# A change to a kernel

A Trainium2 kernel in Tile. Each change is traced through the code before it is run; then its result is given, and at the end why.

## The inputs

From the reference program:

~~~python
D_MODEL = 1024
BATCH = 1
SEQ = 512
DEPTH = 1
CHUNK = 64
EPS = 1e-6
HG_HEADS = 4
HG_DK = 128
HG_DV = 128
HG_WIDTH = HG_HEADS * HG_DK
HG_VWIDTH = HG_HEADS * HG_DV
DN_HEADS = 4
DN_DK = 128
DN_DV = 128
DN_KW = DN_HEADS * DN_DK
DN_VW = DN_HEADS * DN_DV
CONV_W = 4
D_FF = -(-8 * D_MODEL // (3 * 256)) * 256
IN_SIZES = (HG_WIDTH, HG_WIDTH, HG_VWIDTH, HG_VWIDTH,
            DN_KW, DN_KW, DN_VW,
            DN_VW, DN_HEADS, DN_HEADS,
            D_MODEL, D_MODEL)
IN_WIDTH = sum(IN_SIZES)
IN_SPLITS = tuple(int(s) for s in np.cumsum(IN_SIZES)[:-1])
kernel_name = "hgrn2_gdn_parallel_hybrid"
_drawn_inputs = setup_inputs
def setup_inputs(seed: int = 0) -> dict:
    key = jax.random.key(seed)
    ks = jax.random.split(key, 20)
    f32 = jnp.float32
    def nrm(k, shape, scale):
        return jax.random.normal(k, shape, f32) * scale
    def gain(k, n):
        return 1.0 + 0.02 * jax.random.normal(k, (DEPTH, n), f32)
    dt = jnp.exp(jax.random.uniform(ks[6], (DEPTH, DN_HEADS), f32, np.log(1e-3), np.log(1e-1)))
    return {
        "x": jax.random.normal(ks[0], (BATCH, SEQ, D_MODEL), f32),
        "hg_lower_bounds": nrm(ks[1], (DEPTH, HG_WIDTH), 0.1),
        "pre_mix_w": gain(ks[2], D_MODEL),
        "w_in": nrm(ks[3], (DEPTH, D_MODEL, IN_WIDTH), D_MODEL ** -0.5),
        "hg_norm_w": gain(ks[4], HG_DV),
        "conv_w": nrm(ks[5], (DEPTH, CONV_W, 2 * DN_KW + DN_VW), CONV_W ** -0.5),
        "dn_a_log": jnp.log(jax.random.uniform(ks[7], (DEPTH, DN_HEADS), f32, 1.0, 16.0)),
        "dn_dt_bias": dt + jnp.log(-jnp.expm1(-dt)),
        "dn_norm_w": gain(ks[8], DN_DV),
        "w_o_hg": nrm(ks[9], (DEPTH, HG_VWIDTH, D_MODEL), HG_VWIDTH ** -0.5),
        "w_o_dn": nrm(ks[10], (DEPTH, DN_VW, D_MODEL), DN_VW ** -0.5),
        "w_out": nrm(ks[11], (DEPTH, D_MODEL, D_MODEL), D_MODEL ** -0.5),
        "post_mix_w": gain(ks[12], D_MODEL),
        "pre_ffn_w": gain(ks[13], D_MODEL),
        "w_gate_up": nrm(ks[14], (DEPTH, D_MODEL, 2 * D_FF), D_MODEL ** -0.5),
        "w_down": nrm(ks[15], (DEPTH, D_FF, D_MODEL), D_FF ** -0.5),
        "post_ffn_w": gain(ks[16], D_MODEL),
    }
def setup_inputs(seed=0):
    import zlib
    import numpy as np
    out = dict(_drawn_inputs(seed))
    spreads = {}
    factors = {'hg_norm_w': 4.676,
     'dn_norm_w': 4.992,
     'post_mix_w': 3.503,
     'pre_ffn_w': 3.299,
     'post_ffn_w': 4.946}
    for name, (base, spread) in spreads.items():
        noise = np.random.default_rng([zlib.crc32(name.encode()), seed]).standard_normal(out[name].shape)
        drawn = base * np.exp(spread * noise) if base else spread * noise
        out[name] = __import__('jax').numpy.asarray(drawn.astype(out[name].dtype))
    for name, factor in factors.items():
        out[name] = (out[name] * factor).astype(out[name].dtype)
    return out
~~~

## The kernel

This version passes the check below. Parts that the changes do not touch are left out, as marked.

~~~python
import math
from contextlib import ExitStack, nullcontext
import numpy as np
import concourse.bass as bass
import concourse.tile as tile
from concourse import mybir
F32 = mybir.dt.float32
F32R = mybir.dt.float32r
BF16 = mybir.dt.bfloat16
U32 = mybir.dt.uint32
AF = mybir.ActivationFunctionType
ALU = mybir.AluOpType
P = 128
S = 512
D = 1024
KD = D // P
NC_ = S // P
NH = 4
DFF = 2816
NF = DFF // P
EPS = 1e-6
NEG = -30000.0
HG_LEVELS = (64, 32, 16, 8, 4, 2, 1)
HG_MASKS = (16, 8, 4, 2, 1)
OFF = dict(hg_q=0, hg_f=512, hg_i=1024, hg_g=1536, dn_q=2048, dn_k=2560, dn_v=3072,
           dn_g=3584, dn_ab=4096, m_a=4104, m_b=5128)
ORDER = ["dn_k", "dn_q", "hg_f", "dn_v", "hg_q", "dn_g", "hg_g", "m_b0", "m_b1", "m_a0", "m_a1"]
def _cols(name):
    if name in ("m_a0", "m_b0"):
        return OFF[name[:3]]
    if name in ("m_a1", "m_b1"):
        return OFF[name[:3]] + 512
    return OFF[name]
class K:
    def __init__(self, ctx, nc, tc, I, out):
        self.nc, self.tc, self.I, self.out = nc, tc, I, out
        e = ctx.enter_context
        self.cp = e(tc.tile_pool(name="cp", bufs=1))
        self.wp = e(tc.tile_pool(name="wp", bufs=1))
        self.bp = e(tc.tile_pool(name="bp", bufs=1))
        self.tp = e(tc.tile_pool(name="tp", bufs=1))
        self.dp = e(tc.tile_pool(name="dp", bufs=1, space=bass.MemoryType.DRAM))
        self.ps = e(tc.tile_pool(name="ps", bufs=1, space=bass.MemoryType.PSUM))
        self.n = self.ncol = self.nraw = 0
        self.log = {}
    def name(self, s):
        self.n += 1
        return f"{s}_{self.n}"
    def slot(self, i, shape, dt=F32):
        return self.bp.tile(shape, dt, tag=f"s{i}", name=self.name(f"s{i}"), bufs=1)
    def dct(self, shape=(P, NH, P), dt=F32):
        return self.tp.tile(list(shape), dt, tag="dct", name=self.name("dct"), bufs=9)
    def hct(self, shape=(P, NH, P), dt=F32):
        return self.tp.tile(list(shape), dt, tag="hct", name=self.name("hct"), bufs=7)
    def st(self):
        return self.tp.tile([P, NH, P], F32, tag="st", name=self.name("st"), bufs=3)
    def sm(self, shape, bufs=1):
        nm = self.name("sm")
        return self.cp.tile(shape, F32, tag=nm, name=nm, bufs=1)
    def col(self):
        if self.ncol % 16 == 0:
            self.cols = self.sm([P, 16])
        self.ncol += 1
        return self.cols[:, (self.ncol - 1) % 16:(self.ncol - 1) % 16 + 1]
    def bank(self, tag, bufs, shape):
        return self.ps.tile(list(shape), F32, tag=tag, name=self.name(tag), bufs=bufs)
    def mm_ps(self, shape=(P, 512)):
        return self.bank("mm", 3, shape)
    def dps(self, shape=(P, NH, P)):
        return self.bank("dps", 3, shape)
    def hps(self, shape=(P, NH, P)):
        return self.bank("hps", 2, shape)
    def wload(self, src, shape):
        nc = self.nc
        n = shape[1] * shape[2]
        with self.tc.high_priority():
            raw = self.wp.tile([P, 1040], F32, tag="raw", name=self.name("raw"), bufs=2)
            hi = self.wp.tile([P, 1040], F32R, tag="whi", name=self.name("whi"), bufs=3)
            lo = self.wp.tile([P, 1040], F32R, tag="wlo", name=self.name("wlo"), bufs=3)
            nc.sync.dma_start(out=raw[:, :n], in_=src)
            nc.scalar.copy(hi[:, :n], raw[:, :n])
            nc.vector.tensor_tensor(out=lo[:, :n], in0=raw[:, :n], in1=hi[:, :n].bitcast(F32),
                                    op=ALU.subtract)
        r = lambda t: t[:, :n].rearrange("p (a b) -> p a b", a=shape[1])
        return r(hi), r(lo)
    def mm3(self, ps, lh, ll, rh, rl, start, stop):
        mm = self.nc.tensor.matmul
        return [mm(ps, lh, rh, start=start, stop=False), mm(ps, lh, rl, start=False, stop=False),
                mm(ps, ll, rh, start=False, stop=stop)]
    def split(self, hi, lo, src, eng=None):
        self.nc.scalar.copy(hi, src)
        self.tt(lo, src, hi.bitcast(F32), ALU.subtract, eng)
    def dense_in(self, name, evac, x=None, fts=range(4)):
        xh, xl = x or (self.xhi, self.xlo)
        for ft in fts:
            wh, wl = self.wload(self.I["w_in_a"][ORDER.index(name) * 4 + ft], (P, KD, P))
            ps = self.mm_ps()
            for k in range(KD):
                for m in self.mm3(ps, wh[:, k, :], wl[:, k, :], xh[k // 4][:, k % 4, :], xl[k // 4][:, k % 4, :],
                                  k == 0, k == KD - 1):
                    self.log.setdefault(name, []).append(m)
            with self.tc.high_priority():
                evac(ft, ps)
        return m
    def sigmoid(self, out, in_, tmp=None):
        a = self.nc.scalar.activation
        t = tmp if tmp is not None else out
        a(t, in_, AF.Exp, scale=-1.0)
        a(t, t, AF.Ln, bias=self.one)
        a(out, t, AF.Exp, scale=-1.0)
    def tt(self, out, a, b, op, eng=None):
        (eng or self.nc.vector).tensor_tensor(out=out, in0=a, in1=b, op=op)
    def stt(self, out, a, s, b, op0, op1):
        self.nc.vector.scalar_tensor_tensor(out=out, in0=a, scalar=s, in1=b, op0=op0, op1=op1)
    def consts(self):
        nc, I = self.nc, self.I
        nc.scalar.preload_act_table_set("natural_log_exp_and_others")
        self.onesr = self.cp.tile([P, P], F32R, name="onesr")
        self.first = nc.vector.memset(self.onesr.bitcast(F32), 1.0)
        self.one = self.cp.tile([P, 1], F32, name="one")
        nc.vector.memset(self.one, 1.0)
        self.eps = self.cp.tile([P, 1], F32, name="eps")
        nc.vector.memset(self.eps, EPS)
        self.lnqs = self.cp.tile([P, 1], F32, name="lnqs")
        nc.vector.memset(self.lnqs, -0.5 * math.log(128.0))
        self.pmw = self.cp.tile([P, KD], F32, name="pmw")
        nc.gpsimd.dma_start(out=self.pmw, in_=I["pre_mix_w"])
        ncm = 3 + len(HG_MASKS)
        self.cm = self.cp.tile([P, ncm, P], F32, name="cm")
        self.ident, self.triu, self.negm = (self.cm[:, i, :] for i in range(3))
        self.hgm = {h: self.cm[:, 3 + i, :] for i, h in enumerate(HG_MASKS)}
        self.cw = self.cp.tile([P, 12, 4], F32, name="cw")
        self.hnw = self.cp.tile([P, 1], F32, name="hnw")
        self.dnw = self.cp.tile([P, 1], F32, name="dnw")
        self.albc = self.cp.tile([P, 2, 4], F32, name="albc")
        self.lbraw = self.cp.tile([P, 4], F32, name="lbraw")
    def load_consts(self):
        nc, I = self.nc, self.I
        nc.sync.dma_start(out=self.cm[:, 1:], in_=I["cmat"][:, 1:])
        nc.gpsimd.dma_start(out=self.cw, in_=I["conv_w"])
        nc.gpsimd.dma_start(out=self.hnw, in_=I["hg_norm_w"])
        nc.gpsimd.dma_start(out=self.dnw, in_=I["dn_norm_w"])
        nc.gpsimd.dma_start(out=self.lbraw, in_=I["hg_lower_bounds"])
        nc.gpsimd.dma_start(out=self.albc[:, 0, :], in_=I["dn_a_log"].partition_broadcast(P))
        nc.gpsimd.dma_start(out=self.albc[:, 1, :], in_=I["dn_dt_bias"].partition_broadcast(P))
    def start(self):
        nc, I = self.nc, self.I
        V, A = nc.vector, nc.scalar
# ... lines 149 to 156 left out
        for k in range(KD):
# ... lines 158 to 160 left out
            if k % 2 == 0:
                raw, hi, lo = (self.wp.tile([P, 1040], F32 if t == "raw" else F32R, tag=t, name=self.name(t), bufs=n)
# ... lines 163 to 182 left out
        A.activation(self.rstd, self.ssq, AF.Ln, scale=1.0 / D, bias=self.eps)
        A.activation(self.rstd, self.rstd, AF.Exp, scale=-0.5)
# ... lines 185 to 213 left out
    def normalise(self):
        self.xhi = [self.slot(i, [P, 4, S], F32R) for i in range(2)]
        self.xlo = [self.slot(2 + i, [P, 4, S], F32R) for i in range(2)]
        for k in range(KD):
            g, j = k // 4, k % 4
            x, h, pw = self.xr[g][:, j, :], self.xhi[g][:, j, :], self.pmw[:, k:k + 1]
            self.tt(x, x, self.rbc, ALU.mult, self.nc.gpsimd)
            self.nc.scalar.activation(h, x, AF.Copy, scale=pw)
            self.stt(self.xlo[g][:, j, :], x, pw, h.bitcast(F32), ALU.mult, ALU.subtract)
    def small_hg(self):
        nc = self.nc
        V, A = nc.vector, nc.scalar
# ... lines 226 to 242 left out
        A.activation(self.ln1m, lb, AF.Ln, scale=-1.0, bias=self.one)
        self.tt(self.dAB, self.ln1m, self.lnlb, ALU.subtract)
    def gates(self):
        nc = self.nc
        V, A = nc.vector, nc.scalar
# ... lines 248 to 254 left out
        A.activation(e, e, AF.Ln, bias=self.one)
# ... lines 256 to 264 left out
        A.activation(ea, ea, AF.Ln, bias=self.one)
# ... lines 266 to 270 left out
        self.tt(self.Gm, self.Gm, lnb.rearrange("p c h -> p (c h)"), ALU.subtract)
        gp = self.dps((16, P))
        nc.tensor.matmul(gp, g, self.triu, start=True, stop=True)
        gs = self.sm([16, P])
        A.copy(gs, gp)
        gd = self.dp.tile([16 * P], F32, name="gd")
        nc.gpsimd.dma_start(out=gd.rearrange("(a b) -> a b", a=16), in_=gs)
        self.gb = self.slot(8, [P, NC_, NH, P])
        self.gdma = nc.gpsimd.dma_start(out=self.gb.rearrange("p c h t -> p (c h t)"), in_=gd.partition_broadcast(P))
    def gates_late(self):
        V, A = self.nc.vector, self.nc.scalar
        self.gl = self.sm([P, NC_, 4])
        V.tensor_copy(self.gl, self.gb[:, :, :, P - 1])
        self.egl = self.sm([P, NC_, 4])
        A.activation(self.egl, self.gl, AF.Exp)
        self.kdw = self.sm([P, NC_, 4])
        self.tt(self.kdw, self.gl, self.Gm.rearrange("p (c h) -> p c h", c=NC_), ALU.subtract)
        A.activation(self.kdw, self.kdw, AF.Exp)
    def conv_evac(self, y, base, scale=None):
        def f(h, ps):
            if scale is not None:
                t = self.dct((P, 512))
                self.tt(t, ps, scale, ALU.mult)
                ps = t
            w = lambda j: self.cw[:, base + h, j:j + 1]
            self.nc.scalar.activation(y[:, h, :], ps, AF.Copy, scale=w(3))
            for s in (1, 2, 3):
                self.stt(y[:, h, s:], ps[:, :S - s], w(3 - s), y[:, h, s:], ALU.mult, ALU.add)
        return f
    def silu(self, y):
        for h in range(0, NH, 2):
            t = self.dct((P, 512)), self.dct((P, 512))
            for i in range(2):
                self.sigmoid(t[i], y[:, h + i, :])
                self.tt(y[:, h + i, :], y[:, h + i, :], t[i], ALU.mult)
    def colsum(self, sq, ct, ps, n=512, after=None):
        hi, lo = ct((P, n), F32R), ct((P, n), F32R)
        self.split(hi, lo, sq)
        ps = ps((P, n))
        with self.tc.issue_after(after.ins) if after else nullcontext():
            self.nc.tensor.matmul(ps, self.onesr, hi, start=True, stop=False)
            self.nc.tensor.matmul(ps, self.onesr, lo, start=False, stop=True)
        return ps
    def l2(self, y, qscale, after):
        nc = self.nc
        A = nc.scalar
        for h in range(NH):
            t = self.dct((P, 512))
            A.activation(t, y[:, h, :], AF.Square)
            ps = self.colsum(t, self.dct, self.dps, after=after[h])
            A.activation(t, ps, AF.Ln, bias=self.eps)
            if qscale:
                A.activation(t, t, AF.Exp, scale=-0.5, bias=self.lnqs)
            else:
                A.activation(t, t, AF.Exp, scale=-0.5)
            self.tt(y[:, h, :], y[:, h, :], t, ALU.mult)
    def dn_scratch(self):
        nc = self.nc
        z = self.dct((P, P))
        with self.tc.issue_after(self.gdma.ins):
            nc.gpsimd.memset(z, 0.0)
        t3 = [self.dp.tile([NC_ * NH, P + 1, P], F32, name=f"scr{i}") for i in range(3)]
        self.full = [t[:, :P, :].rearrange("h j i -> j h i") for t in t3]
        self.blk = lambda i, d, m, n, s=1: bass.AP(t3[i].tensor, t3[i].offset + d,
                                                   [[32 * P + 32, 4 * NC_ * NH], [s * P, m], [1, n]])
        nc.gpsimd.dma_start(out=self.full[2], in_=z.unsqueeze(1).to_broadcast([P, NC_ * NH, P]))
    def dn_decay(self, c):
        lm = self.dct()
        gmb = self.Gm[:, c * 4:c * 4 + 4].unsqueeze(2).to_broadcast([P, NH, P])
        self.tt(lm, self.gb[:, c], gmb, ALU.subtract)
        self.stt(lm, lm, 0.0, self.negm.unsqueeze(1).to_broadcast([P, NH, P]), ALU.min, ALU.add)
        self.nc.scalar.activation(lm, lm, AF.Exp)
        return lm
    def dn_early(self):
        nc = self.nc
        self.B = self.slot(9, [P, NC_, NH, P])
        self.U = self.slot(10, [P, NC_, NH, P])
        w = self.slot(15, [P, 2048])
        Bb = w[:, :1024].rearrange("p (i j) -> p i j", i=32)
        for c in range(NC_):
            self.dn_kk(c)
            if c % 2:
                hs = slice(c * NH - NH, c * NH + NH)
                nc.gpsimd.dma_start(out=self.full[0][:, hs], in_=self.B[:, c - 1:c + 1].rearrange("p c h t -> p (c h) t"))
        for i in range(2):
            nc.gpsimd.dma_start(out=Bb[i * 64:i * 64 + 64], in_=self.blk(0, 0, 32, 32))
        with self.tc.high_priority():
            self.dn_sub(Bb, w[:, 1024:1536].rearrange("p (i j) -> p i j", i=32), w[:, 1536:])
    def dn_kk(self, c):
        nc = self.nc
        cs = slice(c * P, c * P + P)
        lm = self.dn_decay(c)
        ps = self.dps()
        for h in range(NH):
            nc.tensor.matmul(ps[:, h, :], self.kT[:, h, cs], self.kT[:, h, cs], start=True, stop=True)
        self.tt(self.B[:, c], ps, lm, ALU.mult)
    def dn_sub(self, Bb, R, tmp):
        nc = self.nc
        V = nc.vector
        with self.tc.issue_after(self.first.ins):
            V.memset(R, 0.0)
        for i in range(2):
# ... lines 373 to 385 left out
    def dn_inv(self, between):
        nc = self.nc
        A, T = nc.scalar, nc.tensor
        CS = range(NC_)
        B, U = ([x[:, c] for c in CS] for x in (self.B, self.U))
        T0 = self.slot(14, [P, NC_, NH, P])
        Tm = [T0[:, c] for c in CS]
        between = iter(between)
        now = self.tc.high_priority
        def products(*lst):
            with now(), self.tc.issue_after(next(between).ins):
                for o, l, r in lst:
                    T.matmul(o, l, r, start=True, stop=True)
        halves = [(slice(i, i + 32), slice(i + 32, i + 64)) for i in (0, 64)]
        for L, _ in halves:
            nc.gpsimd.dma_start(out=T0[L, :, :, L].rearrange("p c h t -> p (c h) t"), in_=self.full[1][L, :, L])
        for c in (0, 2):
            hs = slice(c * NH, c * NH + 2 * NH)
            nc.gpsimd.dma_start(out=self.U[:, c:c + 2].rearrange("p c h t -> p (c h) t"), in_=self.full[2][:, hs])
        P1 = []
        for c in CS:
            ps = self.dps()
            P1.append(self.dct())
            for L, H in halves:
                products(*((ps[H, h, :32], B[c][L, h, H], Tm[c][L, h, L]) for h in range(NH)))
                with now():
                    A.copy(P1[c][H, :, :32].rearrange("p h (q e) -> p h e q", e=2),
                           ps[H, :, :32].rearrange("p h (e q) -> p h e q", e=2))
        for c in CS:
            ps = self.dps()
            for L, H in halves:
                products(*((ps[L, h, :32], P1[c][H, h, :32], U[c][H, h, H]) for h in range(NH)))
                with now():
                    A.mul(U[c][L, :, H], ps[L, :, :32], -1.0)
        for c in CS:
            ps = self.dps()
            with now(), self.tc.issue_after(next(between).ins):
                for h in range(NH):
                    T.transpose(ps[:64, h, :64], U[c][:64, h, :64], self.ident[:64, :64])
            Tm[c] = self.dct()
            with now():
                A.copy(Tm[c][:64, :, :64], ps[:64, :, :64])
        H = slice(64, P)
        L = slice(0, 64)
        P1 = []
        for c in CS:
            ps = self.dps()
            products(*((ps[H, h, L], B[c][L, h, H], Tm[c][L, h, L]) for h in range(NH)))
            P1.append(self.dct())
            with now():
                A.copy(P1[c][H, :, L], ps[H, :, L])
        for c in CS:
            ps = self.dps()
            products(*((ps[L, h, L], P1[c][H, h, L], U[c][H, h, H]) for h in range(NH)))
            with now():
                A.mul(U[c][L, :, H], ps[L, :, L], -1.0)
    def dn_prep(self, c):
        nc = self.nc
        A, T = nc.scalar, nc.tensor
        cs = slice(c * P, c * P + P)
        lm = self.dn_decay(c)
        ps = self.dps()
        for h in range(NH):
            T.matmul(ps[:, h, :], self.kT[:, h, cs], self.qT[:, h, cs], start=True, stop=True)
        self.tt(self.B[:, c], ps, lm, ALU.mult)
        ps = self.dps()
        for h in range(NH):
            T.transpose(ps[:, h, :], self.kT[:, h, cs], self.ident)
        eg = self.gb[:, c]
        A.activation(eg, eg, AF.Exp)
        self.stt(self.kT[:, :, cs], self.kT[:, :, cs], -1.0, eg, ALU.mult, ALU.mult)
        self.tt(self.qT[:, :, cs], self.qT[:, :, cs], eg, ALU.mult)
        self.tt(self.gb[:, c], ps, self.kdw[:, c, :].unsqueeze(2).to_broadcast([P, NH, P]), ALU.mult)
    def dn_step(self, c):
        nc = self.nc
        V, A, T = nc.vector, nc.scalar, nc.tensor
        cs = slice(c * P, c * P + P)
        ps = self.dps()
# ... lines 464 to 468 left out
        Y = self.dct()
        A.copy(Y, ps)
        ps = self.dps()
# ... lines 472 to 481 left out
        if c < NC_ - 1:
# ... lines 483 to 486 left out
            if c:
                for h in range(NH):
                    self.stt(Sn[:, h, :], self.Sd[:, h, :], self.egl[:, c, h:h + 1], ps[:, h, :],
                             ALU.mult, ALU.add)
            else:
                V.tensor_copy(Sn, ps)
            self.Sd = Sn
        return self.head_norm(c, o, self.gdn, self.odn, self.dct, self.dps)
    def head_norm(self, c, o, gate, dst, ct, ps):
        nc = self.nc
        A = nc.scalar
        cs = slice(c * P, c * P + P)
        r = ct((P, 512))
        A.activation(r, o.rearrange("p h t -> p (h t)"), AF.Square)
        og = ct()
        self.tt(og, o, gate[:, :, cs], ALU.mult)
        yield
        sp = self.colsum(r, ct, ps)
        A.activation(r, sp, AF.Ln, scale=1.0 / P, bias=self.eps)
        A.activation(r, r, AF.Exp, scale=-0.5)
        self.tt(og, og, r.rearrange("p (h t) -> p h t", h=NH), ALU.mult)
        hi, lo = dst
        self.split(hi[:, :, cs], lo[:, :, cs], og)
    def hg_prep(self):
        nc = self.nc
        V, A = nc.vector, nc.scalar
        f = self.hf
        self.hk = self.slot(13, [P, NC_, NH, P])
        for c in range(NC_):
            fc, kc = f[:, c], self.hk[:, c]
            e = self.hct()
            A.activation(e, fc, AF.Abs)
            A.activation(e, e, AF.Exp, scale=-1.0)
            A.activation(e, e, AF.Ln, bias=self.one)
            self.stt(kc, fc, 0.0, e, ALU.max, ALU.add)
            self.stt(fc, fc, 0.0, e, ALU.min, ALU.subtract)
            z = self.hct()
            for h in range(NH):
                A.activation(kc[:, h, :], kc[:, h, :], AF.Exp, scale=-1.0, bias=self.ln1m[:, h:h + 1])
                A.activation(z[:, h, :], fc[:, h, :], AF.Abs, bias=self.dAB[:, h:h + 1])
                V.tensor_scalar(out=fc[:, h, :], in0=fc[:, h, :], scalar1=self.ln1m[:, h:h + 1],
                                scalar2=self.lnlb[:, h:h + 1], op0=ALU.add, op1=ALU.max)
            A.activation(z, z, AF.Exp, scale=-1.0)
            A.activation(z, z, AF.Ln, bias=self.one)
            self.tt(z, z, fc, ALU.add)
            for h in range(NH):
                V.tensor_tensor_scan(out=fc[:, h, :], data0=self.onesr.bitcast(F32), data1=z[:, h, :], initial=0.0,
                                     op0=ALU.mult, op1=ALU.add)
    def hg_attn(self, c, out):
        nc = self.nc
        V, A, T = nc.vector, nc.scalar, nc.tensor
        b, k, q = self.hf[:, c], self.hk[:, c], self.hq[:, c]
        AT = self.hct()
        out.append(AT)
        pr = self.hct()
        self.tt(pr, k, q, ALU.mult, nc.gpsimd)
        ps = self.colsum(pr.rearrange("p h t -> p (h t)"), self.hct, self.hps)
        self.tt(AT, ps.rearrange("p (h t) -> p h t", h=NH), self.ident.unsqueeze(1).to_broadcast([P, NH, P]), ALU.mult)
        v = lambda x: x.rearrange("p h (n two) -> p h n two", two=2)
        bv, qv, kv, av = v(b), v(q), v(k), v(AT)
        E = self.hct((P, NH, 64))
        self.tt(E, bv[:, :, :, 1], bv[:, :, :, 0], ALU.subtract, nc.gpsimd)
        A.activation(E, E, AF.Exp)
        self.tt(E, E, qv[:, :, :, 1], ALU.mult)
        self.tt(E, E, kv[:, :, :, 0], ALU.mult)
        ps = self.colsum(E.rearrange("p h n -> p (h n)"), self.hct, self.hps, 256)
        V.copy_predicated(av[:, :, :, 1], self.hgm[1].rearrange("p (n two) -> p n two", two=2)[:, :, 1].bitcast(U32)
                          .unsqueeze(1).to_broadcast([P, NH, 64]), ps.rearrange("p (h n) -> p h n", h=NH))
        yield
        for lev in HG_LEVELS[:-1]:
            v = lambda x: x.rearrange("p h (n two t) -> p (h n) two t", two=2, t=lev)
            n = NH * P // (2 * lev)
            E = self.hct()
            Ev, bv, qv, kv = v(E), v(b), v(q), v(k)
            ref = bv[:, :, 0, lev - 1:lev].to_broadcast([P, n, lev])
            self.tt(Ev[:, :, 1, :], bv[:, :, 1, :], ref, ALU.subtract, nc.gpsimd)
            self.tt(Ev[:, :, 0, :], ref, bv[:, :, 0, :], ALU.subtract, nc.gpsimd)
            A.activation(E, E, AF.Exp)
            self.tt(Ev[:, :, 1, :], Ev[:, :, 1, :], qv[:, :, 1, :], ALU.mult)
            self.tt(Ev[:, :, 0, :], Ev[:, :, 0, :], kv[:, :, 0, :], ALU.mult)
            ps = self.hps()
            if lev >= 32:
                for i in range(0, P, 2 * lev):
                    for h in range(NH):
                        T.matmul(ps[i:i + lev, h, :lev], E[:, h, i:i + lev], E[:, h, i + lev:i + 2 * lev],
                                 start=True, stop=True)
                    A.copy(AT[i:i + lev, :, i + lev:i + 2 * lev], ps[i:i + lev, :, :lev])
                yield
                continue
            for h in range(NH):
                T.matmul(ps[:, h, :], E[:, h, :], E[:, h, :], start=True, stop=True)
            V.copy_predicated(AT, self.hgm[lev].bitcast(U32).unsqueeze(1).to_broadcast([P, NH, P]), ps)
            yield
    def hg_step(self, c, AT):
        nc = self.nc
        V, A, T = nc.vector, nc.scalar, nc.tensor
        b, k, q = self.hf[:, c], self.hk[:, c], self.hq[:, c]
        vv = lambda h: self.vhg[:, c, h * P:h * P + P]
        o = self.hps()
        for h in range(NH):
            T.matmul(o[:, h, :], vv(h), AT[:, h, :], start=(h == 0), stop=(c == 0), skip_group_check=True)
        if c < NC_ - 1:
            kd = self.hct()
            self.tt(kd, b[:, :, P - 1:P].to_broadcast([P, NH, P]), b, ALU.subtract, nc.gpsimd)
            A.activation(kd, kd, AF.Exp)
            self.tt(kd, kd, k, ALU.mult)
            ps = self.hps()
            for h in range(NH):
                T.transpose(ps[:, h, :], kd[:, h, :], self.ident)
            kt = self.hct()
            A.copy(kt, ps)
            ps = self.hps()
            for h in range(NH):
                T.matmul(ps[:, h, :], kt[:, h, :], vv(h), start=True, stop=True)
        A.activation(b, b, AF.Exp)
        if c:
            self.tt(q, q, b, ALU.mult)
            for h in range(NH):
                T.matmul(o[:, h, :], self.Sh[:, h, :], q[:, h, :], start=False, stop=True, skip_group_check=True)
        if c < NC_ - 1:
            Sn = self.st()
            if c:
                for h in range(NH):
                    self.stt(Sn[:, h, :], self.Sh[:, h, :], b[:, h, P - 1:P], ps[:, h, :],
                             ALU.mult, ALU.add)
            else:
                V.tensor_copy(Sn, ps)
            self.Sh = Sn
        return self.head_norm(c, o, self.ghg, self.ohg, self.hct, self.hps)
    def gate_evac(self, g, w):
        def f(h, ps):
            t = g[:, h, :]
            self.sigmoid(t, ps)
            self.stt(t, ps, w, t, ALU.mult, ALU.mult)
        return f
    def mixers(self):
        nc = self.nc
        V, A = nc.vector, nc.scalar
        cm = lambda t: (lambda h, ps: A.copy(t[:, :, h, :], ps.rearrange("p (c t) -> p c t", c=NC_)))
        run = lambda g: [None for _ in g]
        self.kT = self.slot(11, [P, NH, S])
        self.dense_in("dn_k", self.conv_evac(self.kT, 4, self.rbc), self.u)
        self.normalise()
        with self.tc.issue_after(self.lasta.ins), self.tc.issue_after(self.lastv.ins):
            self.gates()
            self.small_hg()
        self.dn_scratch()
        self.silu(self.kT)
        self.hf = self.slot(6, [P, NC_, NH, P])
        self.dense_in("hg_f", cm(self.hf), fts=range(2))
        self.l2(self.kT, False, [self.log["hg_f"][i] for i in (30, 34, 38, 42)])
        self.dn_early()
        self.dense_in("hg_f", cm(self.hf), fts=range(2, 4))
        self.gates_late()
        self.qT = self.slot(12, [P, NH, S])
        self.dense_in("dn_q", self.conv_evac(self.qT, 0))
        self.silu(self.qT)
        self.vT = self.slot(7, [P, NH, S])
        self.dense_in("dn_v", self.conv_evac(self.vT, 8))
        self.l2(self.qT, True, [self.log["dn_v"][i] for i in (38, 50, 62, 74)])
        self.gdn = self.slot(5, [P, NH, S])
        self.dense_in("dn_g", self.gate_evac(self.gdn, self.dnw))
        early, eg = {}, {}
        def qe(i, ps):
            early[i] = self.hct((P, 512))
            A.copy(early[i], ps)
        def gge(i, ps):
            eg[i] = self.hct((P, 512))
            self.sigmoid(eg[i], ps)
            self.stt(eg[i], ps, self.hnw, eg[i], ALU.mult, ALU.mult)
        self.hg_prep()
        self.silu(self.vT)
        self.dense_in("hg_q", qe)
        self.dense_in("hg_g", gge, fts=range(2))
        self.dn_inv((self.log["hg_q"] + self.log["hg_g"])[43::3])
        for c in range(NC_):
            self.dn_prep(c)
        self.odn = [self.slot(14 + i, [P, NH, S], F32R) for i in range(2)]
        prev = None
        for c in range(NC_):
            n = self.dn_step(c)
            next(n)
            if prev:
                run(prev)
            prev = n
        run(prev)
        early_b = self.dp.tile([4, P, S], F32, name="early_b")
        def gate_out(ft, ps):
            t = self.hct((P, 512))
            self.sigmoid(t, ps)
            nc.gpsimd.dma_start(out=early_b[ft], in_=t)
        self.dense_in("m_b0", gate_out)
        self.hq = self.slot(11, [P, NC_, NH, P])
        self.ghg = self.slot(12, [P, NH, S])
        for i in range(4):
            nc.gpsimd.tensor_copy(self.hq[:, :, i, :], early[i].rearrange("p (c t) -> p c t", c=NC_))
        for i in range(2):
            nc.gpsimd.tensor_copy(self.ghg[:, i, :], eg[i])
        at = []
        run(self.hg_attn(0, at))
        self.dense_in("hg_g", self.gate_evac(self.ghg, self.hnw), fts=range(2, 4))
        self.ohg = [self.slot(7 + i, [P, NH, S], F32R) for i in range(2)]
        for c in range(NC_):
            nxt = self.hg_attn(c + 1, at) if c + 1 < NC_ else iter(())
            for _ in range(3):
                next(nxt, None)
            n = self.hg_step(c, at[c])
            next(n)
            run(nxt)
            run(n)
        self.mb = [self.slot(9 + i, [P, NH, S]) for i in range(2)]
        nc.gpsimd.dma_start(out=self.mb[0], in_=early_b.rearrange("f p t -> p f t"))
        def y_dn(ft, ps):
            y = self.mb[ft // 4][:, ft % 4, :]
            if ft < 4:
                self.tt(y, ps, y, ALU.mult)
            else:
                A.copy(y, ps)
        self.y_proj(0, self.odn, y_dn)
        def gate_b(ft, ps):
            self.sigmoid(ps, ps)
            y = self.mb[1][:, ft, :]
            self.tt(y, ps, y, ALU.mult)
        self.dense_in("m_b1", gate_b)
        self.ma = [self.slot((6, 13)[i], [P, NH, S]) for i in range(2)]
        for i in range(2):
            self.dense_in(f"m_a{i}", lambda ft, ps: self.sigmoid(self.ma[i][:, ft, :], ps))
    def y_proj(self, m, o, evac):
        for ch in range(4):
            wh, wl = self.wload(self.I["w_o"][m, ch], (P, 4, 256))
            for f2 in range(2):
                sl = slice(f2 * P, f2 * P + P)
                ps = self.mm_ps()
                for k in range(4):
                    self.mm3(ps, wh[:, k, sl], wl[:, k, sl], o[0][:, k, :], o[1][:, k, :], k == 0, k == 3)
                evac(ch * 2 + f2, ps)
    def y_hg(self, ft, ps):
        t = self.ma[ft // 4][:, ft % 4, :]
        self.tt(t, ps, t, ALU.mult)
        self.tt(t, t, self.mb[ft // 4][:, ft % 4, :], ALU.add)
        self.split(self.mhi[ft // 4][:, ft % 4, :], self.mlo[ft // 4][:, ft % 4, :], t)
    def merge(self):
        self.mhi = [self.slot(i, [P, 4, S], F32R) for i in range(2)]
        self.mlo = [self.slot(2 + i, [P, 4, S], F32R) for i in range(2)]
        self.y_proj(1, self.ohg, self.y_hg)
    def rstd_of(self, parts, n):
        A = self.nc.scalar
        r, bias = self.col(), self.eps
        if len(parts) == 2:
            bias = self.col()
            self.nc.vector.tensor_scalar(out=bias, in0=parts[0], scalar1=1.0 / n, scalar2=EPS, op0=ALU.mult, op1=ALU.add)
        A.activation(r, parts[-1], AF.Ln, scale=1.0 / n, bias=bias)
        A.activation(r, r, AF.Exp, scale=-0.5)
        return r
    def out_proj(self):
        nc = self.nc
        A, T = nc.scalar, nc.tensor
# ... lines 744 to 749 left out
        W = []
# ... lines 751 to 768 left out
        def mms(c, ps, nh, ks):
            ts = slice(c * P, c * P + P)
            for k in ks:
                wh, wl = (w[:, k % 2, :] for w in W[nh * 4 + k // 2])
                mh, ml = self.mhi[k // 4][:, k % 4, ts], self.mlo[k // 4][:, k % 4, ts]
                T.matmul(ps, mh, wh, start=k == 0, stop=False)
                T.matmul(ps, mh, wl, start=False, stop=False)
                T.matmul(ps, ml, wh, start=False, stop=k == KD - 1)
        def post(c, v):
            ts = slice(c * P, c * P + P)
            for nh in range(2):
                ps = self.dps()
                for j in range(4):
                    T.transpose(ps[:, j, :], v[nh][:, j * P:j * P + P], self.ident)
                self.split(self.vhi[nh][:, :, ts], self.vlo[nh][:, :, ts], ps)
# ... lines 784 to 814 left out
    def operand(self, src):
        if self.half is None:
            self.half = [self.wp.tile([P, 1040], F32R, tag=t, name=self.name(t), bufs=3) for t in ("whi", "wlo")]
            o = [t[:, :512] for t in self.half]
        else:
            o = [t[:, 512:1024] for t in self.half]
            self.half = None
        self.split(o[0], o[1], src)
        return o
    def block_sums(self, A, tmp, dst):
        hi, lo = A
        H, L = slice(256, 512), slice(0, 256)
# ... lines 827 to 829 left out
        S_ = [([], []) for _ in range(4)]
        for j in (slice(0, 2), slice(2, 4)):
            def block(i, t, eng=None):
                a = tmp()
                self.tt(a, hi[i][:, j, t].bitcast(F32), lo[i][:, j, t].bitcast(F32), ALU.add, eng)
                return a
            def put(i, src):
                d = dst(i, j)
                self.split(d[0], d[1], src)
                for o, x in zip(S_[i], d):
                    o += [x[:, 0], x[:, 1]]
# ... lines 841 to 853 left out
    def winograd(self, raw, A, c12, c21, c22):
        nc = self.nc
        with self.tc.high_priority(offset=200):
            B11, _, B22, B21 = (raw[:, i] for i in range(4))
            t13, t24 = (self.wp.tile([P, 1040], F32, tag="raw", name=self.name("raw"), bufs=2)[:, :1024]
# ... lines 859 to 862 left out
            W = [[t.rearrange("p (k f) -> p k f", k=4) for t in self.operand(x)]
# ... lines 864 to 868 left out
        def first():
            prod(0, "A11", X, True)
            with now():
                nc.scalar.copy(s1, X)
            prod(1, "S1", Wb, True)
            with now():
                self.tt(s15, Wb, s1, ALU.add)
        def second():
            prod(2, "S2", Y, True)
            with now():
                self.tt(s16, Y, s1, ALU.add)
            prod(3, "A12", X, False)
            prod(4, "S3", Y, False)
            with now():
                self.tt(c22, Y, s15, ALU.add)
            prod(5, "S4", Wb, False)
            with now():
                self.tt(c12, Wb, s16, ALU.add)
        def third():
            prod(6, "A22", Y, False)
            with now():
                self.tt(c21, Y, s1, ALU.add)
        return X, first, second, third
    def product(self, i, W, A, ps, start):
        wh, wl = W
        ah, al = A
        mm = self.nc.tensor.matmul
        for k in range(4):
            mm(ps, wh[:, k, :], ah[k], start=start and k == 0, stop=False, skip_group_check=True)
            mm(ps, wh[:, k, :], al[k], start=False, stop=False, skip_group_check=True)
            mm(ps, wl[:, k, :], ah[k], start=False, stop=k == 3, skip_group_check=True)
    def ftmp(self):
        if self.fhalf is None:
            self.fhalf = self.hct((P, 512))
            return self.fhalf[:, :256]
        t, self.fhalf = self.fhalf[:, 256:], None
        return t
    def ffn(self):
        nc = self.nc
        A = nc.scalar
        self.half = self.fhalf = None
        gt = []
        def gslot(i):
            if i % 4 == 0:
                gt.append(self.slot((4, 13, 11, 12, 14, 15)[i // 4], [P, 4, S]))
            return gt[i // 4][:, i % 4, :]
        def mms(ps, w, ts):
            for k in range(KD):
                self.mm3(ps[:, ts], w[0][:, k, :], w[1][:, k, :], self.vhi[k // 4][:, k % 4, ts],
                         self.vlo[k // 4][:, k % 4, ts], k == 0, k == KD - 1)
        load = lambda ft, gu: self.wload(self.I["w_gu"][ft, gu], (P, KD, P))
        def evac(t, g, u):
            with self.tc.high_priority():
                self.sigmoid(t, g)
                self.tt(t, t, g, ALU.mult)
                self.tt(t, t, u, ALU.mult)
# ... lines 925 to 934 left out
        L = self.block_sums((self.vhi, self.vlo), lambda: next(sp), lambda i, j: (so[i][:, 0, j], so[i][:, 1, j]))
# ... lines 936 to 974 left out
    def down(self):
        nc = self.nc
        A, T, g = nc.scalar, nc.tensor, nc.gpsimd
        L, H = slice(0, 256), slice(256, 512)
        KT = 4
        now = self.tc.high_priority
        def left(k, half):
            with self.tc.high_priority():
                t = self.hct((P, 2, 256), F32R)
                self.split(t[:, 0], t[:, 1], self.gt[k // 4][:, k % 4, half * 256:half * 256 + 256])
            return t
        def prod(ps, a, w, c, st, sp, n=slice(0, 512), off=0):
            ts = slice(c % 2 * P, c % 2 * P + P)
            gh, gl = a[:, 0, ts], a[:, 1, ts]
            cols = slice(off + n.start, off + n.stop)
            T.matmul(ps[:, n], gh, w[0][:, cols], start=st, stop=False, skip_group_check=True)
            T.matmul(ps[:, n], gh, w[1][:, cols], start=False, stop=False, skip_group_check=True)
            T.matmul(ps[:, n], gl, w[0][:, cols], start=False, stop=sp, skip_group_check=True)
        def load(k):
            return [x[:, 0] for x in self.wload(self.I["w_down"][k], (P, 1, D))]
# ... lines 995 to 1001 left out
        def square(src, acc):
            A.activation(self.dct((P, 512))[:, :src.shape[-1]], src, AF.Square, accum_out=acc)
        def residual(o, r, h, pool=False):
            if pool:
                A.activation(o, o, AF.Copy, scale=r)
                self.tt(o, o, h, ALU.add, g)
            else:
                self.stt(o, o, r, h, ALU.mult, ALU.add)
        def finish(c, ps):
            for nh in range(2):
                square(ps[nh], sq[c][nh])
                self.tt(fc(c, nh), ps[nh], w1[nh], ALU.mult)
            r = self.rstd_of(sq[c], D)
            for nh in range(2):
                residual(fc(c, nh), r, self.h[c][nh])
                nc.sync.dma_start(out=self.out[c, :, nh * 512:nh * 512 + 512], in_=fc(c, nh))
        ps = {(c, nh): self.dps((P, 512)) if c * 2 + nh < 3 else self.mm_ps() for c in range(2) for nh in range(2)}
# ... lines 1019 to 1024 left out
        held = [[self.slot(i, [P, 2, D], F32R) for i in js] for js in ((8, 9), (10, 0))]
        late = []
        for k in range(NF):
# ... lines 1028 to 1030 left out
            else:
                i = k - NF + KT
                with now():
                    raw = self.wp.tile([P, 1040], F32, tag="raw", name=self.name("raw"), bufs=2)[:, :D]
# ... lines 1035 to 1049 left out
        bias, r, parts = self.col(), self.col(), [self.col() for _ in range(2)]
# ... lines 1051 to 1054 left out
        Z = [self.mm_ps() for _ in range(2)]
# ... lines 1056 to 1066 left out
        A.activation(r, parts[1], AF.Ln, scale=1.0 / D, bias=bias)
        A.activation(r, r, AF.Exp, scale=-0.5)
        for nh, n in ((1, slice(0, 512)), (0, L), (0, H)):
            o = fc(3, nh)[:, n]
            residual(o, r, self.h[3][nh][:, n], n is L)
            nc.sync.dma_start(out=self.out[3, :, nh * 512 + n.start:nh * 512 + n.stop], in_=o)
    def run(self):
        for f in (self.consts, self.start, self.mixers, self.merge, self.out_proj, self.ffn, self.down):
            f()
# ... lines 1076 to 1110 left out
def kernel(**inputs):
# ... lines 1112 to 1115 left out
    arrays, I = {}, {}
    for n, a in layouts(inputs).items():
        arrays[f"in_{n}_dram"] = a
        I[n] = nc.dram_tensor(f"in_{n}_dram", a.shape, mybir.dt.from_np(a.dtype), kind="ExternalInput").ap()
    out = nc.dram_tensor("out_0_dram", (1, S, D), F32, kind="ExternalOutput").ap()
# ... lines 1121 to 1126 left out
~~~

## The check

Each version is built for the chip and then run in the instruction-level simulator with its race detector on. The run must end, and the outputs must be finite and agree with the reference within bounds. A version can fail by a data race, a semaphore race, a deadlock, NaN or inf, wrong values, a read of memory that it has not written, or a refusal by the build. The simulator fills memory that was never written with NaN and refuses most reads of bytes that still belong to an earlier tile. Tile gives a tile its slot at its first write; tiles of one tag take their slots in the order in which the code first writes them, while other ready work may be reordered; a deadlock over slots is found when the kernel is built.

## Change 1, to the kernel above

~~~diff
--- before.py
+++ after.py
@@ -52,6 +52,8 @@
         return self.tp.tile(list(shape), dt, tag="dct", name=self.name("dct"), bufs=9)
     def hct(self, shape=(P, NH, P), dt=F32):
         return self.tp.tile(list(shape), dt, tag="hct", name=self.name("hct"), bufs=7)
+    def spill(self):
+        return self.tp.tile([P, 512], F32, tag="out", name=self.name("out"), bufs=1)
     def st(self):
         return self.tp.tile([P, NH, P], F32, tag="st", name=self.name("st"), bufs=3)
     def sm(self, shape, bufs=1):
@@ -319,11 +321,10 @@
             A.activation(t, y[:, h, :], AF.Square)
             ps = self.colsum(t, self.dct, self.dps, after=after[h])
             A.activation(t, ps, AF.Ln, bias=self.eps)
-            if qscale:
-                A.activation(t, t, AF.Exp, scale=-0.5, bias=self.lnqs)
-            else:
+            e = A.activation(t, t, AF.Exp, scale=-0.5, bias=self.lnqs) if qscale else \
                 A.activation(t, t, AF.Exp, scale=-0.5)
-            self.tt(y[:, h, :], y[:, h, :], t, ALU.mult)
+            m = nc.vector.tensor_tensor(out=y[:, h, :], in0=y[:, h, :], in1=t, op=ALU.mult)
+        return e, m
     def dn_scratch(self):
         nc = self.nc
         z = self.dct((P, P))
@@ -532,38 +533,43 @@
             for h in range(NH):
                 V.tensor_tensor_scan(out=fc[:, h, :], data0=self.onesr.bitcast(F32), data1=z[:, h, :], initial=0.0,
                                      op0=ALU.mult, op1=ALU.add)
-    def hg_attn(self, c, out):
+    def hg_decay(self, c, lev):
+        v = lambda x: x.rearrange("p h (n two t) -> p (h n) two t", two=2, t=lev)
+        n = NH * P // (2 * lev)
+        E = self.hct()
+        Ev, bv, kv = v(E), v(self.hf[:, c]), v(self.hk[:, c])
+        ref = bv[:, :, 0, lev - 1:lev].to_broadcast([P, n, lev])
+        self.tt(Ev[:, :, 1, :], bv[:, :, 1, :], ref, ALU.subtract, self.nc.gpsimd)
+        self.tt(Ev[:, :, 0, :], ref, bv[:, :, 0, :], ALU.subtract, self.nc.gpsimd)
+        self.nc.scalar.activation(E, E, AF.Exp)
+        self.tt(Ev[:, :, 0, :], Ev[:, :, 0, :], kv[:, :, 0, :], ALU.mult)
+        return E
+    def hg_attn(self, c, out, decays={}):
         nc = self.nc
         V, A, T = nc.vector, nc.scalar, nc.tensor
         b, k, q = self.hf[:, c], self.hk[:, c], self.hq[:, c]
         AT = self.hct()
         out.append(AT)
-        pr = self.hct()
+        pr = self.dct()
         self.tt(pr, k, q, ALU.mult, nc.gpsimd)
-        ps = self.colsum(pr.rearrange("p h t -> p (h t)"), self.hct, self.hps)
+        ps = self.colsum(pr.rearrange("p h t -> p (h t)"), self.dct, self.hps)
         self.tt(AT, ps.rearrange("p (h t) -> p h t", h=NH), self.ident.unsqueeze(1).to_broadcast([P, NH, P]), ALU.mult)
         v = lambda x: x.rearrange("p h (n two) -> p h n two", two=2)
         bv, qv, kv, av = v(b), v(q), v(k), v(AT)
-        E = self.hct((P, NH, 64))
+        E = self.dct((P, NH, 64))
         self.tt(E, bv[:, :, :, 1], bv[:, :, :, 0], ALU.subtract, nc.gpsimd)
         A.activation(E, E, AF.Exp)
         self.tt(E, E, qv[:, :, :, 1], ALU.mult)
         self.tt(E, E, kv[:, :, :, 0], ALU.mult)
-        ps = self.colsum(E.rearrange("p h n -> p (h n)"), self.hct, self.hps, 256)
+        ps = self.colsum(E.rearrange("p h n -> p (h n)"), self.dct, self.hps, 256)
         V.copy_predicated(av[:, :, :, 1], self.hgm[1].rearrange("p (n two) -> p n two", two=2)[:, :, 1].bitcast(U32)
                           .unsqueeze(1).to_broadcast([P, NH, 64]), ps.rearrange("p (h n) -> p h n", h=NH))
         yield
         for lev in HG_LEVELS[:-1]:
             v = lambda x: x.rearrange("p h (n two t) -> p (h n) two t", two=2, t=lev)
-            n = NH * P // (2 * lev)
-            E = self.hct()
-            Ev, bv, qv, kv = v(E), v(b), v(q), v(k)
-            ref = bv[:, :, 0, lev - 1:lev].to_broadcast([P, n, lev])
-            self.tt(Ev[:, :, 1, :], bv[:, :, 1, :], ref, ALU.subtract, nc.gpsimd)
-            self.tt(Ev[:, :, 0, :], ref, bv[:, :, 0, :], ALU.subtract, nc.gpsimd)
-            A.activation(E, E, AF.Exp)
+            E = decays[lev] if lev in decays else self.hg_decay(c, lev)
+            Ev, qv = v(E), v(q)
             self.tt(Ev[:, :, 1, :], Ev[:, :, 1, :], qv[:, :, 1, :], ALU.mult)
-            self.tt(Ev[:, :, 0, :], Ev[:, :, 0, :], kv[:, :, 0, :], ALU.mult)
             ps = self.hps()
             if lev >= 32:
                 for i in range(0, P, 2 * lev):
@@ -582,20 +588,20 @@
         V, A, T = nc.vector, nc.scalar, nc.tensor
         b, k, q = self.hf[:, c], self.hk[:, c], self.hq[:, c]
         vv = lambda h: self.vhg[:, c, h * P:h * P + P]
-        o = self.hps()
+        o = self.dps()
         for h in range(NH):
             T.matmul(o[:, h, :], vv(h), AT[:, h, :], start=(h == 0), stop=(c == 0), skip_group_check=True)
         if c < NC_ - 1:
-            kd = self.hct()
+            kd = self.dct()
             self.tt(kd, b[:, :, P - 1:P].to_broadcast([P, NH, P]), b, ALU.subtract, nc.gpsimd)
             A.activation(kd, kd, AF.Exp)
             self.tt(kd, kd, k, ALU.mult)
-            ps = self.hps()
+            ps = self.dps()
             for h in range(NH):
                 T.transpose(ps[:, h, :], kd[:, h, :], self.ident)
-            kt = self.hct()
+            kt = self.dct()
             A.copy(kt, ps)
-            ps = self.hps()
+            ps = self.dps()
             for h in range(NH):
                 T.matmul(ps[:, h, :], kt[:, h, :], vv(h), start=True, stop=True)
         A.activation(b, b, AF.Exp)
@@ -612,7 +618,7 @@
             else:
                 V.tensor_copy(Sn, ps)
             self.Sh = Sn
-        return self.head_norm(c, o, self.ghg, self.ohg, self.hct, self.hps)
+        return self.head_norm(c, o, self.ghg, self.ohg, self.dct, self.dps)
     def gate_evac(self, g, w):
         def f(h, ps):
             t = g[:, h, :]
@@ -634,31 +640,35 @@
         self.silu(self.kT)
         self.hf = self.slot(6, [P, NC_, NH, P])
         self.dense_in("hg_f", cm(self.hf), fts=range(2))
-        self.l2(self.kT, False, [self.log["hg_f"][i] for i in (30, 34, 38, 42)])
+        norm = self.l2(self.kT, False, [self.log["hg_f"][i] for i in (30, 34, 38, 42)])
         self.dn_early()
         self.dense_in("hg_f", cm(self.hf), fts=range(2, 4))
-        self.gates_late()
+        with self.tc.issue_after(norm[0].ins), self.tc.issue_after(norm[1].ins):
+            self.gates_late()
         self.qT = self.slot(12, [P, NH, S])
         self.dense_in("dn_q", self.conv_evac(self.qT, 0))
         self.silu(self.qT)
         self.vT = self.slot(7, [P, NH, S])
         self.dense_in("dn_v", self.conv_evac(self.vT, 8))
-        self.l2(self.qT, True, [self.log["dn_v"][i] for i in (38, 50, 62, 74)])
         self.gdn = self.slot(5, [P, NH, S])
         self.dense_in("dn_g", self.gate_evac(self.gdn, self.dnw))
-        early, eg = {}, {}
+        self.l2(self.qT, True, [self.log["dn_g"][i] for i in (6, 18, 30, 42)])
+        early_q, early_g, early_b = (self.dp.tile([n, P, S], F32, name=f"early_{t}") for n, t in ((4, "q"), (2, "g"), (4, "b")))
         def qe(i, ps):
-            early[i] = self.hct((P, 512))
-            A.copy(early[i], ps)
+            t = self.spill()
+            A.copy(t, ps)
+            nc.gpsimd.dma_start(out=early_q[i], in_=t)
         def gge(i, ps):
-            eg[i] = self.hct((P, 512))
-            self.sigmoid(eg[i], ps)
-            self.stt(eg[i], ps, self.hnw, eg[i], ALU.mult, ALU.mult)
+            t = self.spill()
+            self.sigmoid(t, ps)
+            self.stt(t, ps, self.hnw, t, ALU.mult, ALU.mult)
+            nc.gpsimd.dma_start(out=early_g[i], in_=t)
         self.hg_prep()
         self.silu(self.vT)
         self.dense_in("hg_q", qe)
         self.dense_in("hg_g", gge, fts=range(2))
         self.dn_inv((self.log["hg_q"] + self.log["hg_g"])[43::3])
+        early_e = {lev: self.hg_decay(0, lev) for lev in HG_LEVELS[:5]}
         for c in range(NC_):
             self.dn_prep(c)
         self.odn = [self.slot(14 + i, [P, NH, S], F32R) for i in range(2)]
@@ -670,20 +680,18 @@
                 run(prev)
             prev = n
         run(prev)
-        early_b = self.dp.tile([4, P, S], F32, name="early_b")
         def gate_out(ft, ps):
-            t = self.hct((P, 512))
+            t = self.spill()
             self.sigmoid(t, ps)
             nc.gpsimd.dma_start(out=early_b[ft], in_=t)
         self.dense_in("m_b0", gate_out)
         self.hq = self.slot(11, [P, NC_, NH, P])
         self.ghg = self.slot(12, [P, NH, S])
-        for i in range(4):
-            nc.gpsimd.tensor_copy(self.hq[:, :, i, :], early[i].rearrange("p (c t) -> p c t", c=NC_))
-        for i in range(2):
-            nc.gpsimd.tensor_copy(self.ghg[:, i, :], eg[i])
+        for c in range(NC_):
+            nc.gpsimd.dma_start(out=self.hq[:, c], in_=early_q[:, :, c * P:c * P + P].rearrange("f p t -> p f t"))
+        nc.gpsimd.dma_start(out=self.ghg[:, :2], in_=early_g.rearrange("f p t -> p f t"))
         at = []
-        run(self.hg_attn(0, at))
+        run(self.hg_attn(0, at, early_e))
         self.dense_in("hg_g", self.gate_evac(self.ghg, self.hnw), fts=range(2, 4))
         self.ohg = [self.slot(7 + i, [P, NH, S], F32R) for i in range(2)]
         for c in range(NC_):
~~~

### Trace

1. Hunks in the diff's order.
- `spill()`: new pool tag `out` in `tp`, `[P, 512]` F32, one buffer, 2048 bytes per partition.
- `l2`: same arithmetic, now returning the last Exp on ScalarE and the last multiply on VectorE.
- `hg_decay(c, lev)`: takes one `hct` tile and makes the decay factors, with the k half multiplied in. `hg_attn` uses it or takes a ready tile from `decays`. `pr`, the 64-wide `E` and the colsum halves move from `hct` to `dct`.
- `hg_step`: `o` and two `ps` move from `hps` to `dps`; `kd`, `kt` move to `dct`; `head_norm` gets `dct`, `dps`.
- `mixers`: `gates_late` is issued after both `norm` instructions. `l2(self.qT)` moves behind `dn_g` and its anchors move to that log. Three DRAM tiles hold early q, g and b. Five decay tiles are built after `dn_inv`.
- `gate_out` uses `spill`; `hq` and half of `ghg` are loaded by DMA instead of GpSimd copies.

2. Space for `out`. The printed pools: `wp` has raw 2 x 4160, whi and wlo 3 x 4160 each, 33280 bytes. Sixteen slots of 8192 give 131072. `tp` had (9 + 7 + 3) x 2048 = 38912 and gains 2048. The sum with `out` is 205312. In `cp`, `cm` is 8 x 512 = 4096, `onesr` 512, `cw` 192, giving 210112. The Trainium skill puts the usable amount near 208 KiB, so about 2,700 are left. Printed small tiles: `one`, `eps`, `lnqs`, `hnw`, `dnw`, `pmw`, `albc`, `lbraw` at 32 padded bytes are 256; `gs` 512; `gl`, `egl`, `kdw` 192; that leaves about 1,750. The tiles of `gates`, `small_hg`, `start` and the column tiles are partly unseen, so the total cannot be formed. No printed line exceeds the limit; a residual doubt stays.

3. PSUM banks. `mm` 3, `dps` 3, `hps` 2 are eight banks before and after; no tag was added there.

4. `l2` return values. `e = A.activation(...) if qscale else A.activation(...)` issues exactly one Exp, and `m` takes the same operands as the old `tt`. After the loop the names hold head 3's pair. `norm[0].ins` and `norm[1].ins` use the attribute that `self.lasta.ins` uses.

5. Can the edge into `gates_late` close a cycle? The kT normalisation needs `hg_f` matmuls 30 to 42, which exist in the log of two tiles of 24 (48 entries), plus `eps` and `kT`. None of these needs `gl`, `egl` or `kdw`. Their readers come later: `dn_prep` reads `kdw`. `dn_early` stands between but calls `dn_decay`, which reads `Gm` and `gb` only. No cycle.

6. Moved qT normalisation. `dense_in("dn_g", ...)` runs first in code, so its log has 4 x 24 = 96 entries, and 6, 18, 30, 42 exist. `gate_evac` writes `gdn` and uses no `dct` tile, so those matmuls never wait for a `dct` slot of `l2`. The first reader of normalised `qT` is `dn_prep`, later. `qT` is slot 12, still its own tile until `ghg`. It closes.

7. Are the q spills written correctly? For ft 0, `t = self.spill()`, ScalarE copies `ps`, then GpSimd's DMA writes `early_q[0]`. For ft 1 the single `out` slot must wait for that DMA's completion, which Tile tracks as a reader. Ft 3 repeats this; then two `gge` trips fill `early_g[0]` and `early_g[1]`, and four `gate_out` trips fill `early_b`. Every spill's last reader is its own DMA, so each slot is released with no dependence on a later writer.

8. Could that slow slot hang `dn_inv`? Its products follow `(log hg_q + log hg_g)[43::3]`: 96 + 48 = 144 entries, 34 anchors. They need 8 + 8 + 4 + 4 + 4 = 28. The matmuls behind the anchors need `mm` banks, the banks need the evacuation, and the evacuation needs the spill DMA. That DMA may queue behind the T0 and U loads on GpSimd. Those loads read `full[1]` and `full[2]`, filled from `dn_sub` (partly left out), called in `dn_early` ahead of `hg_q`. Nothing printed there waits on a product, so the chain has an end.

9. DRAM tiles in one generator with `bufs=1`: could q, g and b share one slot? Names differ: `early_q`, `early_g`, `early_b`. `dn_scratch` makes `scr0..2` in the same form through one comprehension and keeps all three in use together in `self.full`. Shapes are [4,128,512], [2,128,512], [4,128,512].

10. Loads back. For c = 0, `hq[:, 0]` is [128, 4, 128] and `early_q[:, :, 0:128]` rearranged is [128, 4, 128]; c = 3 takes 384:512. This equals the old mapping of head i, chunk c. `ghg[:, :2]` is [128, 2, 512], matching `early_g`; heads 2 and 3 come from the later `hg_g` tiles. DMA between HBM and SBUF is legal. The Trainium skill says a DMA that reads what another wrote needs the completion semaphore; Tile tracks these pool tiles and supplies that wait. Slots 11 and 12 wait for the last reads of `kT` and `qT` in the delta steps, which precede in code.

11. `hg_decay` operands. For lev 64, n = 512 / 128 = 4, `ref` is [128, 4, 64]; for lev 2, n = 128. Both halves of `E` are subtracted before Exp, so all bytes are written. GpSimd sees only SBUF tiles, never PSUM. `hf[:, 0]` and `hk[:, 0]` come from `hg_prep`, and `hf` is overwritten only by `A.activation(b, b, AF.Exp)` in `hg_step(0)`, after attention. The q multiply touches half 1 and the k multiply half 0, so splitting them changes no value.

12. `hct` slots, seven. Levels 64, 32, 16, 8, 4 hold five across the delta steps. Between them and `hg_attn(0)`, `dn_step` and `head_norm` use `dct`, and `gate_out` now uses `out`: no other `hct` is asked for. `AT` is the sixth, level 2's `E` the seventh. With `pr` and the colsum pairs in `dct`, no eighth is needed before an early tile is released. For chunk 1, `AT` plus one `E` at a time meets at most `at[0]`. It holds to chunk 3.
Does a default `decays={}` leak chunk 0's tiles? The loop calls `self.hg_attn(c + 1, at)` without them, and the dict is never written. Closed.

13. `dct` slots, nine. Attention writes pr, hi, lo, E, hi, lo; each dies within its colsum or use. `hg_step` adds `kd`, `kt`, then `r`, `og`; after attention's remaining levels, `hi`, `lo`. In `run(nxt)` no `dct` tile is made, so `r` and `og` waiting there block nothing. Four live tiles fit.

14. `dps` slots, three, in `hg_step(1)`: `o`, the transpose, the state product. `o` stays open until the `start=False` matmuls from `Sh`; the transpose is released by `A.copy(kt, ps)`, the product by the `stt` into `Sn`. `next(n)` reads `o` for Square and the gate multiply, releasing it. The colsum in `run(n)` is the fourth tile and takes the transpose's slot or a later one. At c = 3 only `o` and colsum are used. `o` sits alone in its bank and only its h = 0 matmul, issued first, has `start`, so that `start` clears no other group's bits, as the Trainium skill requires of two groups in one bank.

15. Weighing. No cycle, unwritten read, wrong operand or lost value appears. The riskiest new access is the five `hct` tiles held through the delta steps, closed by `t = self.spill()` in `gate_out` and by the colsum tiles moving to `dct`. The 2048 added bytes remain the one total that cannot be formed. The forecast is a pass, with a build refusal for space as the chief alternative.

Verdict before the run: it passes the check (chance of passing: 77 in 100).

### Result

The version passed the check. It also gave the right result on a Trainium2 chip.

## Why change 1 passed

A near version deadlocked:

~~~text
DeadlockException: Deadlock detected!
Tile hct_376_2428 (needed by I-2430, InstTensorTensor from kernel.py::114) is waiting for a slot of tag 'hct' of pool 'tp' (bufs=7); all of that tag's slots are held by hct_286_1979, hct_287_1984, hct_288_1989, hct_289_1994, hct_290_1999, hct_374_2425, hct_375_2427.
Tile s6_539_3317 (needed by I-3350, InstActivation from kernel.py::110) is waiting for a slot of tag 's6' of pool 'bp' (bufs=1); all of that tag's slots are held by s6_92_672.
Tile mm_556_3427 (needed by I-3428, InstMatmult from kernel.py::90) is waiting for a slot of tag 'mm' of pool 'ps' (bufs=3); all of that tag's slots are held by mm_544_3325, mm_548_3359, mm_552_3393.
[cut]
~~~

From that version to this one:

~~~diff
--- before.py
+++ after.py
@@ -551,16 +551,16 @@
         AT = self.hct()
         out.append(AT)
-        pr = self.hct()
+        pr = self.dct()
         self.tt(pr, k, q, ALU.mult, nc.gpsimd)
-        ps = self.colsum(pr.rearrange("p h t -> p (h t)"), self.hct, self.hps)
+        ps = self.colsum(pr.rearrange("p h t -> p (h t)"), self.dct, self.hps)
         self.tt(AT, ps.rearrange("p (h t) -> p h t", h=NH), self.ident.unsqueeze(1).to_broadcast([P, NH, P]), ALU.mult)
         v = lambda x: x.rearrange("p h (n two) -> p h n two", two=2)
         bv, qv, kv, av = v(b), v(q), v(k), v(AT)
-        E = self.hct((P, NH, 64))
+        E = self.dct((P, NH, 64))
         self.tt(E, bv[:, :, :, 1], bv[:, :, :, 0], ALU.subtract, nc.gpsimd)
         A.activation(E, E, AF.Exp)
         self.tt(E, E, qv[:, :, :, 1], ALU.mult)
         self.tt(E, E, kv[:, :, :, 0], ALU.mult)
-        ps = self.colsum(E.rearrange("p h n -> p (h n)"), self.hct, self.hps, 256)
+        ps = self.colsum(E.rearrange("p h n -> p (h n)"), self.dct, self.hps, 256)
         V.copy_predicated(av[:, :, :, 1], self.hgm[1].rearrange("p (n two) -> p n two", two=2)[:, :, 1].bitcast(U32)
                           .unsqueeze(1).to_broadcast([P, NH, 64]), ps.rearrange("p (h n) -> p h n", h=NH))
~~~

The change keeps five `hct` tiles alive from `early_e = {lev: self.hg_decay(0, lev) for lev in HG_LEVELS[:5]}` until the level loop of `hg_attn(0, at, early_e)` reads them. Seven slots exist, so two are free.

In the passing version `pr = self.dct()`, `E = self.dct((P, NH, 64))` and `self.colsum(..., self.dct, self.hps)` leave only `AT` to join the five: six tiles, then a seventh for level 2.

The near version took `pr` and the colsum halves from `hct`. Its message names seven holders: `hct_286_1979` to `hct_290_1999`, which are likely the five decay tiles, then `hct_374_2425` and `hct_375_2427`. By the naming order these are likely `pr` and `hi`, and the waiting `hct_376_2428` is `lo`, first written by the subtract in `split`. `AT` has no slot yet, because its first write follows the colsum.

`pr` cannot be freed, because that subtract reads it; `hi` likewise. The decay tiles are freed only by the matmuls of the level loop, whose `hps` tiles are first written after those of both colsums, and the second colsum needs `hct` tiles behind `lo`. That closes the cycle. The waits on `s6` and `mm` are likely downstream: `self.ma` needs the slot of `hf`.

The rule is stated under "The check": a tile gets its slot at first write, in code order per tag.

The trace in hindsight. The forecast was right. Step 12 decided it: five decay tiles, `AT` and level 2's `E` fill seven, with "`pr` and the colsum pairs in `dct`".

Step 5 is false in "reads `Gm` and `gb` only": `dn_decay` also reads `self.negm`, which does not touch the conclusion. The other recounted numbers hold: 210112 bytes, about 2,700 left, then about 1,750; 34 anchors against 28 used; logs of 48 and 96 entries.

The pass settles the open space total of step 2, and the doubts in steps 8, 10 and 12 that rested on left-out lines of `dn_sub` and `dn_step`. Step 9's view of the DRAM tiles was an inference; the run bears it out.

To carry over. When tiles of a pooled tag are made early and held until a later stage, add to them the most other tiles of that tag in use at one time before the stage's first release, including scratch inside helpers such as `colsum`, and compare with `bufs`.
